# A change to a kernel

A Trainium2 kernel in raw Bass. Each change is traced through the code before it is run; then its result is given, and at the end why.

## The inputs

From the reference program:

~~~python
D_MODEL = 2048
BATCH = 1
SEQ = 256
DEPTH = 1
MLA_HEADS = 16
MLA_QK_DIM = 128
MLA_V_DIM = 128
MLA_Q_RANK = 512
MLA_KV_RANK = 256
IDX_HEADS = 16
IDX_DIM = 64
IDX_TOPK_MAX = 256
Q_BLOCK = 128
GLA_HEADS = 4
GLA_KEY_DIM = D_MODEL // 2
GLA_VAL_DIM = D_MODEL
GLA_GATE_RANK = 16
GLA_GATE_TAU = 16.0
GLA_CHUNK = 64
FFN_HIDDEN = -(-8 * D_MODEL // (3 * 256)) * 256
N_MIXERS = 2
DEEPNORM_ALPHA = (2 * DEPTH) ** 0.25
DEEPNORM_BETA = (8 * DEPTH) ** -0.25
NORM_EPS = 1e-5
kernel_name = "hybrid_dsa_gla_deepnorm"
_drawn_inputs = setup_inputs
def setup_inputs(seed: int = 0) -> dict:
    key = jax.random.key(seed)
    ks = iter(jax.random.split(key, 64))
    def nrm(shape, scale):
        return jax.random.normal(next(ks), shape, jnp.float32) * scale
    def gain(n):
        return 1.0 + nrm((n,), 0.02)
    D, F = D_MODEL, FFN_HIDDEN
    beta = DEEPNORM_BETA
    inp = {"x": nrm((BATCH, SEQ, D), 1.0)}
    inp["l0_w_in"] = nrm((D, MLA_Q_RANK + MLA_KV_RANK + IDX_DIM + IDX_HEADS), D ** -0.5)
    inp["l0_q_norm"] = gain(MLA_Q_RANK)
    inp["l0_kv_norm"] = gain(MLA_KV_RANK)
    inp["l0_w_uq"] = nrm((MLA_Q_RANK, MLA_HEADS * MLA_QK_DIM), MLA_Q_RANK ** -0.5)
    inp["l0_w_qidx"] = nrm((MLA_Q_RANK, IDX_HEADS * IDX_DIM), MLA_Q_RANK ** -0.5)
    inp["l0_w_uk"] = nrm((MLA_HEADS, MLA_QK_DIM, MLA_KV_RANK), MLA_KV_RANK ** -0.5)
    inp["l0_w_uv"] = nrm((MLA_HEADS, MLA_KV_RANK, MLA_V_DIM), MLA_KV_RANK ** -0.5)
    inp["l0_w_out"] = nrm((MLA_HEADS * MLA_V_DIM, D), beta * (MLA_HEADS * MLA_V_DIM) ** -0.5)
    inp["l0_ln1_g"] = gain(D)
    inp["l0_ln1_b"] = nrm((D,), 0.02)
    inp["l0_ffn_gate"] = nrm((D, F), D ** -0.5)
    inp["l0_ffn_up"] = nrm((D, F), D ** -0.5)
    inp["l0_ffn_down"] = nrm((F, D), beta * F ** -0.5)
    inp["l0_ln2_g"] = gain(D)
    inp["l0_ln2_b"] = nrm((D,), 0.02)
    inp["l1_w_in"] = nrm((D, 2 * GLA_KEY_DIM + 2 * GLA_VAL_DIM + GLA_GATE_RANK), D ** -0.5)
    inp["l1_w_gk_up"] = nrm((GLA_GATE_RANK, GLA_KEY_DIM), GLA_GATE_RANK ** -0.5)
    inp["l1_b_gk"] = nrm((GLA_KEY_DIM,), 0.1)
    inp["l1_head_norm"] = gain(GLA_VAL_DIM // GLA_HEADS)
    inp["l1_w_out"] = nrm((GLA_VAL_DIM, D), beta * GLA_VAL_DIM ** -0.5)
    inp["l1_ln1_g"] = gain(D)
    inp["l1_ln1_b"] = nrm((D,), 0.02)
    inp["l1_ffn_gate"] = nrm((D, F), D ** -0.5)
    inp["l1_ffn_up"] = nrm((D, F), D ** -0.5)
    inp["l1_ffn_down"] = nrm((F, D), beta * F ** -0.5)
    inp["l1_ln2_g"] = gain(D)
    inp["l1_ln2_b"] = nrm((D,), 0.02)
    return inp
def setup_inputs(seed=0):
    import zlib
    import numpy as np
    out = dict(_drawn_inputs(seed))
    spreads = {}
    factors = {'l0_q_norm': 5.219,
     'l0_kv_norm': 8.0,
     'l0_ln1_g': 2.674,
     'l0_ln1_b': 2.734,
     'l0_ln2_g': 2.791,
     'l0_ln2_b': 2.75}
    for name, (base, spread) in spreads.items():
        noise = np.random.default_rng([zlib.crc32(name.encode()), seed]).standard_normal(out[name].shape)
        drawn = base * np.exp(spread * noise) if base else spread * noise
        out[name] = __import__('jax').numpy.asarray(drawn.astype(out[name].dtype))
    for name, factor in factors.items():
        out[name] = (out[name] * factor).astype(out[name].dtype)
    return out
~~~

## The kernel

This version passes the check below. Parts that the changes do not touch are left out, as marked.

~~~python
from contextlib import ExitStack
import numpy as np
import concourse.bass as bass
from concourse import mybir
F32 = mybir.dt.float32
F32R = mybir.dt.float32r
ACT = mybir.ActivationFunctionType
ALU = mybir.AluOpType
AX = mybir.AxisListType
P = 128
D = 2048
S = 256
TOK = S // P
KD = D // P
# ... lines 15 to 18 left out
HEADS = 16
# ... lines 20 to 22 left out
KF = FFN // P
# ... lines 24 to 31 left out
GROUPS = HEADS // GH
# ... lines 33 to 36 left out
RAW_ELEMS = 2048
HALF = RAW_ELEMS // 2
RING = 4
R_IN = 0
X_BLOCKS = (0, 2)
IN_BLOCKS = (1, 3, 4, 5, 6, 7, 8, 9)
R_QIDX = 10
R_GROUP = 12
# ... lines 45 to 50 stand in the diff
M_GROUP = M_QIDX + IDX_HEADS * IDX_DIM // P
M_PER_GROUP = 2 * GH + TOK
M_OUT = M_GROUP + GROUPS * M_PER_GROUP
M_DOWN = M_OUT + KD
def ring_index(v):
    x_before = sum(1 for b in X_BLOCKS for h in (0, 1) if 2 * b + h < v)
    return v - x_before
def layer_kernel(nc, a):
    ctx = ExitStack()
    with ctx:
        def sb(name, shape, dt=F32):
            return ctx.enter_context(nc.sbuf_tensor(name, shape, dt))
        def sem(name):
            return ctx.enter_context(nc.semaphore(name))
        raw = sb("raw", [P, RING, RAW_ELEMS])
        w_hi = sb("w_hi", [P, RING, HALF], F32R)
        w_lo = sb("w_lo", [P, RING, HALF], F32R)
        base_a = nc.sbuf_base
        act_t = sb("act_t", [P, KD, 2, S], F32R)
        base_r = nc.sbuf_base
        hid_t = sb("hid_t", [P, KF, 2, S], F32R)
        xn = sb("xn", [P, TOK, D])
        ident = sb("ident", [P, P])
        low = sb("low", [P, 2, S])
        comb = sb("comb", [P, 2, S])
# ... lines 76 to 82 stand in the diff
            def place(name, shape, dt=F32):
                t = nc.alloc_sbuf_tensor_at(name, shape, dt, offset=offset[0])
                offset[0] += int(np.prod(shape[1:])) * 4
                return t
            return place
# ... lines 88 to 96 left out
        o_t = place("o_t", [P, HEADS, 2, S], F32R)
# ... lines 98 to 106 left out
        prob_t = place("prob_t", [P, 2, KEYS])
        sq = place("sq", [P, Q_RANK])
        rms_g = place("rms_g", [P, KQ + KV])
        ln1_rows = at(base_r + (KF * 2 * S - 2 * D) * 4)("ln1_rows", [P, 2, D])
        ln2_rows = at(base_a)("ln2_rows", [P, 2, D])
# ... lines 112 to 122 stand in the diff
        acc = ctx.enter_context(nc.psum_tensor("acc", [P, 4, 512], F32))
# ... lines 124 to 129 stand in the diff
        ln2_rows_full = sem("ln2_rows_full")
        out_done = sem("out_done")
        hi_done = sem("hi_done")
        lo_done = sem("lo_done")
        pe_used = sem("pe_used")
# ... lines 135 to 138 left out
        rms_inv = sem("rms_inv")
# ... lines 140 to 161 left out
        pv_full = sem("pv_full")
        o_hi = sem("o_hi")
        o_lo = sem("o_lo")
# ... lines 165 to 168 left out
        var_done = sem("var_done")
        sqrt_done = sem("sqrt_done")
        rstd_done = sem("rstd_done")
        xhat_done = sem("xhat_done")
        xt_full = sem("xt_full")
# ... lines 174 to 179 stand in the diff
        ffn_sig = sem("ffn_sig")
        ffn_hid = sem("ffn_hid")
        ffn_hi = sem("ffn_hi")
        ffn_lo = sem("ffn_lo")
        x1_step = sem("x1_step")
# ... lines 185 to 193 left out
        w_out_rows, w_gu_rows, w_down_rows = flat("w_out"), flat("w_gu"), flat("w_down")
        def used_out(tile, half):
            return (pe_used, KD + tile + 1) if half == 0 else (acc_full, M_OUT + tile + 1)
        def used_ffn(tile, j):
            return (pe_used, 2 * KD + 3 * tile + j + 1) if j < 3 else (ffn_full, tile + 1)
        def used_down(tile, j):
            return (pe_used, 2 * KD + 3 * KF + 7 * tile + j + 1) if j < 7 else (acc_full, M_DOWN + tile + 1)
        def used_static(v):
            if v < 2 * R_QIDX:
                return pe_used, sum(1 for b in IN_BLOCKS for h in (0, 1) if 2 * b + h <= v)
            if v < 2 * R_GROUP:
                return acc_full, 2 * (v - 2 * R_QIDX) + 2
            if v < 2 * R_OUT:
                g, j = divmod(v - 2 * R_GROUP, 4)
                return acc_full, M_GROUP + g * M_PER_GROUP + (2, 4, 8, 10)[j]
# ... lines 209 to 217 stand in the diff
                    row = a["ln_rows"][first + n:first + n + 1, :].broadcast_to([P, D])
                    sp.dma_start(dst[:, n, :], row).then_inc(full, 16)
            for r in range(R_QIDX):
                if r in X_BLOCKS:
                    load(r, r % RING, RAW_ELEMS, a["x_t"][X_BLOCKS.index(r)], first=r < RING)
                else:
                    load(r, r % RING, 2 * W_IN, a["w_in"][in_raw[r]], first=r < RING)
            for n in range(2):
                load(R_QIDX + n, (R_QIDX + n) % RING, RAW_ELEMS, a["w_qidx"][n])
            for g in range(GROUPS):
                r = R_GROUP + 2 * g
                load(r, r % RING, RAW_ELEMS, a["w_uq"][g])
                load(r + 1, (r + 1) % RING, RAW_ELEMS, a["w_ukv"][g])
                if g == 0:
                    sp.dma_start(xn[:], a["x"].rearrange("(t p) d -> p t d", p=P)).then_inc(xn_full, 16)
            with sp.Fori(0, KD // RING) as i:
                for j in range(RING):
                    load(R_OUT + i * RING + j, j, RAW_ELEMS, w_out_rows[bass.ds((i * RING + j) * P, P), :])
            sp.wait_ge(pv_full, HEADS)
# ... lines 237 to 243 stand in the diff
            rows(ln2_rows, 2, ln2_rows_full)
            with sp.Fori(1, KD) as i:
                for j in range(RING):
                    load(R_DOWN + i * RING + j, j, 11 * P, w_down_rows[bass.ds((i * RING + j) * P, P), :])
            for c in range(4):
                for t in range(TOK):
                    sp.wait_ge(y_done, 2 * c + t + 1)
                    sp.dma_start(a["out"][t * P:(t + 1) * P, c * 512:(c + 1) * 512],
                                 xn[:, t, c * 512:(c + 1) * 512]).then_inc(out_done, 16)
# ... lines 253 to 258 stand in the diff
                if half == 0:
                    act.wait_ge(raw_full[r % RING], 16 * (r // RING + 1))
                if r in X_BLOCKS:
                    k0 = 8 * X_BLOCKS.index(r) + 4 * half
                    src = raw[:, r % RING, half * HALF:(half + 1) * HALF].rearrange("p (k s) -> p k s", s=S)
                    act.activation(act_t[:, k0:k0 + 4, 0, :], src, ACT.Copy).then_inc(hi_done, 1)
# ... lines 265 to 269 left out
                n = W_IN if r < R_QIDX else HALF
                act.activation(w_hi[:, w % RING, 0:n], raw[:, r % RING, half * n:(half + 1) * n],
                               ACT.Copy).then_inc(hi_done, 1)
            def take_low(m):
                act.wait_ge(acc_full, m + 1)
# ... lines 275 to 284 stand in the diff
                               accum_out=ssq[:, 2 * t:2 * t + 1]).then_inc(ssq_done, 1)
                act.wait_ge(ssq_done, 2 * t + 1)
                act.activation(sq[:, 0:KV_RANK], acc[:, 2 * t + 1, 0:KV_RANK], ACT.Square,
                               accum_out=ssq[:, 2 * t + 1:2 * t + 2]).then_inc(ssq_done, 1)
                act.wait_ge(ssq_done, 2 * t + 2)
            act.wait_ge(rms_var, 2)
            act.activation(rms_v, rstd4, ACT.Sqrt).then_inc(rms_sqrt, 1)
            for t in range(TOK):
                c = Q_RANK + KV_RANK
                act.activation(proj[:, t, c:c + IDX_DIM], acc[:, 2 * t + 1, KV_RANK:KV_RANK + IDX_DIM],
                               ACT.Copy).then_inc(proj_done, 1)
# ... lines 296 to 302 stand in the diff
            act.wait_ge(rms_full, 16)
            act.wait_ge(const_full, 16)
            for n in range(KQ + KV):
                act.wait_ge(proj_t, (n | 1) + 1)
                dst = cq_t[:, n, 0, :] if n < KQ else ckv_t[:, n - KQ, 0, :]
                act.activation(dst, tp[:, n // 2, (n % 2) * S:(n % 2 + 1) * S], ACT.Copy,
                               scale=rms_g[:, n:n + 1]).then_inc(c_hi, 1)
            act.wait_ge(proj_t, KQ + KV + 1)
            act.activation(kidx_t[:], tp[:, 3, 0:S], ACT.Copy).then_inc(c_hi, 1)
# ... lines 312 to 317 left out
            for h in range(IDX_HEADS):
# ... lines 319 to 321 left out
                act.activation(relu[:, h % 2, :], tp[:, h % 4, 0:KEYS], ACT.Relu,
                               scale=IDX_SCALE).then_inc(relu_done, 1)
            def piece(s):
# ... lines 325 to 329 left out
                else:
                    for t in range(TOK):
                        m = m0 + 8 + t
                        act.wait_ge(acc_full, m + 1)
                        act.activation(v_n[:, g % 2, t, 0:S], acc[:, m % 4, 0:S], ACT.Copy)\
                           .then_inc(low_done, 1)
            for s in range(4):
# ... lines 337 to 348 stand in the diff
                        cols = slice(0, P) if t == 0 else slice(P, KEYS)
                        act.activation(prob[:, s % 3, cols], neg_s[:, s % 2, cols], ACT.Exp, scale=-1.0,
                                       bias=row_min[:, s % 2, t:t + 1],
                                       accum_out=row_sum[:, s % 2, t:t + 1]).then_inc(exp_done, 1)
# ... lines 353 to 355 left out
            def hi_loop(used, raw_count, half, slot, n=HALF, first=None):
                first = half * n if first is None else first
                if half == 0:
                    act.wait_ge(raw_full[slot], 16 * raw_count)
                act.wait_ge(*used)
                act.activation(w_hi[:, (2 * slot + half) % RING, 0:n], raw[:, slot, first:first + n],
                               ACT.Copy).then_inc(hi_done, 1)
            def take_low_loop(m, bank, c):
                act.wait_ge(acc_full, m + 1)
                act.wait_ge(comb_done, m - 1)
                act.activation(low[:, c, :], acc[:, bank, S:2 * S], ACT.Copy).then_inc(low_done, 1)
            def out_tile(c, i):
                tile = RING * i + c
                for half in (0, 1):
                    hi_loop(used_out(tile - 2, half), R_OUT // RING + 1 + i, half, c)
                take_low_loop(M_OUT + tile - 2, (c - 2) % 4, c % 2)
            out_tile(2, 0)
            out_tile(3, 0)
# ... lines 374 to 385 stand in the diff
                               ACT.Identity, scale=ln1_gb[:, 0, k:k + 1],
                               bias=ln1_gb[:, 1, k:k + 1]).then_inc(xt_hi, 1)
            def ffn_low_step(tile, c):
                act.wait_ge(ffn_full, tile + 1)
                act.activation(low[:], acc[:, 2 * c:2 * c + 2, S:2 * S], ACT.Copy).then_inc(ffn_low, 1)
# ... lines 391 to 393 left out
            def ffn_hi_step(tile):
                act.wait_ge(ffn_hid, tile + 1)
                act.activation(hid_flat[:, bass.ds(tile * 2 * S, S)], hid[:], ACT.Copy).then_inc(ffn_hi, 1)
            def ffn_tile(c, i, older=True):
                tile = 2 * i + c
                for j in range(4):
                    hi_loop(used_ffn(tile - 1, j), R_FFN // RING + 1 + i, j % 2, 2 * c + j // 2)
                    if j == 0 and older:
                        ffn_silu_step(tile - 2)
                    if j == 1 and older:
                        ffn_hi_step(tile - 2)
                ffn_low_step(tile - 1, 1 - c)
            ffn_tile(1, 0, older=False)
            with act.Fori(1, KF // 4) as i:
                ffn_tile(0, i)
                ffn_tile(1, i)
            act.wait_ge(x1_step, 16)
            with act.Fori(KF // 4, KF // 2) as i:
                ffn_tile(0, i)
                ffn_tile(1, i)
            def down_half(j, i):
                used = used_down(i, j - 4) if j >= 4 else \
                    used_ffn(KF - 1, j) if isinstance(i, int) and i == 0 else used_down(i - 1, j + 4)
                hi_loop(used, R_DOWN // RING + 1 + i, j % 2, j // 2,
                        n=DOWN_K[j] * P, first=(j % 2) * DOWN_K[0] * P)
# ... lines 419 to 428 left out
            def down_tile(c, i):
                for j in range(8):
                    down_half(j, 2 * i + c)
                    if j == 3:
                        take_low_loop(M_DOWN + 2 * i + c - 1, 1 - c, 1 - c)
            down_tile(1, 0)
            with act.Fori(1, KD // 2) as i:
# ... lines 436 to 441 stand in the diff
            for c in range(4):
                for t in range(TOK):
                    piece_ = xn[:, t, c * 512:(c + 1) * 512]
                    act.activation(piece_, piece_, ACT.Identity, scale=ln_r[:, t:t + 1],
                                   bias=ln_nmr[:, t:t + 1]).then_inc(y_norm, 1)
        @block.vector
        def _(dve):
            def lo_static(v):
                r, half = divmod(v, 2)
                dve.wait_ge(hi_done, v + 1)
                if r in X_BLOCKS:
                    k0 = 8 * X_BLOCKS.index(r) + 4 * half
                    src = raw[:, r % RING, half * HALF:(half + 1) * HALF].rearrange("p (k s) -> p k s", s=S)
                    dve.tensor_tensor(act_t[:, k0:k0 + 4, 1, :], src, act_t[:, k0:k0 + 4, 0, :],
                                      ALU.subtract).then_inc(lo_done, 1)
                    return
                w = ring_index(v)
                n = W_IN if r < R_QIDX else HALF
                dve.tensor_tensor(w_lo[:, w % RING, 0:n], raw[:, r % RING, half * n:(half + 1) * n],
                                  w_hi[:, w % RING, 0:n], ALU.subtract).then_inc(lo_done, 1)
            def combine(m, dst):
                dve.wait_ge(low_done, m + 1)
                dve.tensor_tensor(dst, acc[:, m % 4, 0:S], low[:, m % 2, :], ALU.add).then_inc(comb_done, 1)
            for v in range(2 * R_QIDX + 2):
                lo_static(v)
            dve.wait_ge(ssq_done, 4)
            for n, width in enumerate((Q_RANK, KV_RANK)):
# ... lines 469 to 476 stand in the diff
            for n in range(KQ + KV):
                dve.wait_ge(c_hi, (n | 1) + 1)
                hi_, lo_ = (cq_t[:, n, 0, :], cq_t[:, n, 1, :]) if n < KQ else \
                    (ckv_t[:, n - KQ, 0, :], ckv_t[:, n - KQ, 1, :])
                dve.scalar_tensor_tensor(out=lo_, in0=tp[:, n // 2, (n % 2) * S:(n % 2 + 1) * S],
                                         scalar=rms_g[:, n:n + 1], in1=hi_, op0=ALU.mult,
                                         op1=ALU.subtract).then_inc(c_lo, 1)
# ... lines 484 to 491 left out
            for h in range(IDX_HEADS):
                dve.wait_ge(relu_done, h + 1)
                for t, cols in blocks:
                    w_idx = proj[:, t, w0 + h:w0 + h + 1]
                    if h == 0:
                        dve.tensor_scalar(score[:, cols], relu[:, 0, cols], w_idx, None, ALU.mult)\
                           .then_inc(score_step, 1)
                    else:
                        dve.wait_ge(score_step, 2 * (h - 1) + t + 1)
                        dve.scalar_tensor_tensor(out=score[:, cols], in0=relu[:, h % 2, cols], scalar=w_idx,
                                                 in1=score[:, cols], op0=ALU.mult, op1=ALU.add)\
# ... lines 503 to 518 left out
            for n in range(TOPK // 8):
                src = score if n == 0 else work
                if n > 0:
                    dve.wait_ge(top_step, 4 * n)
                for t, cols in blocks:
                    dve.max(top8[:, t, :], src[:, cols]).then_inc(top_step, 1)
                for t, cols in blocks:
                    dve.wait_ge(top_step, 4 * n + t + 1)
                    dve.match_replace(work[:, cols], top8[:, t, :], src[:, cols], TAKEN).then_inc(top_step, 1)
                if n % 2 == 0:
                    piece(n // 2)
                else:
                    lo_static(2 * R_GROUP + 4 + n // 2)
            dve.wait_ge(top_step, 4 * (TOPK // 8))
            dve.tensor_tensor(key_bias[:], work[:], score[:], ALU.is_equal).then_inc(bias_raw, 1)
            dve.wait_ge(bias_raw, 1)
# ... lines 535 to 540 stand in the diff
                                             scalar=-ATTN_SCALE, in1=key_bias[:], op0=ALU.mult,
                                             op1=ALU.add).then_inc(neg_done, 1)
                    if s >= 1:
                        dve.wait_ge(exp_done, 2 * s)
                        dve.reciprocal(row_inv[:, s % 2, :], row_sum[:, (s - 1) % 2, :]).then_inc(inv_done, 1)
# ... lines 546 to 549 left out
                if s == HEADS:
                    dve.wait_ge(exp_done, 2 * s)
                    dve.reciprocal(row_inv[:, s % 2, :], row_sum[:, (s - 1) % 2, :]).then_inc(inv_done, 1)
                if 1 <= s <= HEADS:
                    dve.wait_ge(inv_done, s)
# ... lines 555 to 564 stand in the diff
                    piece(s + 4)
            def lo_loop(v, half, slot, n=HALF, first=None):
                first = half * n if first is None else first
                dve.wait_ge(hi_done, v + 1)
                h = (2 * slot + half) % RING
                dve.tensor_tensor(w_lo[:, h, 0:n], raw[:, slot, first:first + n], w_hi[:, h, 0:n],
                                  ALU.subtract).then_inc(lo_done, 1)
            def combine_loop(m, bank, c):
                dve.wait_ge(low_done, m + 1)
                dve.tensor_tensor(comb[:, c % 2, :], acc[:, bank, 0:S], low[:, c % 2, :], ALU.add)\
                   .then_inc(comb_done, 1)
            def residual(n, bank, tile):
                col = bass.ds(tile * P, P)
                dve.wait_ge(m_tp, n + 1)
                dve.scalar_tensor_tensor(out=xn[:, :, col], in0=xn[:, :, col], scalar=ALPHA,
                                         in1=tp[:, bank, 0:S].rearrange("p (t s) -> p t s", t=TOK),
                                         op0=ALU.mult, op1=ALU.add).then_inc(res_done, 1)
                dve.wait_ge(res_done, n + 1)
                for t in range(TOK):
                    dve.bn_stats(stats[:, t, bass.ds(tile * 6, 6)], xn[:, t, col]).then_inc(stat_done, 1)
            dve.wait_ge(xn_full, 16)
            def out_tile(c, i, with_residual=True):
                tile = RING * i + c
                for half in (0, 1):
                    lo_loop(2 * R_OUT + 2 * tile + half, half, c)
                combine_loop(M_OUT + tile - 2, (c - 2) % 4, c)
                if with_residual:
                    residual(tile - 3, (c - 3) % 4, tile - 3)
            out_tile(2, 0, with_residual=False)
            out_tile(3, 0)
# ... lines 595 to 605 stand in the diff
                for t in range(TOK):
                    dve.bn_aggr(mean_var[:, 2 * t:2 * t + 2], stats[:, t, :])\
                       .then_inc(aggr_done, 1)
                dve.wait_ge(aggr_done, TOK * which)
                dve.tensor_scalar(ln_v, mean_var[:, 1:4:2], EPS, None, ALU.add).then_inc(var_done, 1)
                dve.wait_ge(sqrt_done, which)
                dve.reciprocal(ln_r, ln_s).then_inc(rstd_done, 1)
                dve.wait_ge(rstd_done, which)
            row_stats(1)
            for c in range(4):
                for t in range(TOK):
                    part = xn[:, t, c * 512:(c + 1) * 512]
# ... lines 618 to 631 stand in the diff
            def ffn_mul(tile):
                dve.wait_ge(ffn_sig, tile + 1)
                dve.tensor_tensor(hid[:], sig[:], comb[:, 1, :], ALU.mult).then_inc(ffn_hid, 1)
            def ffn_lo_step(tile):
                dve.wait_ge(ffn_hi, tile + 1)
                dve.tensor_tensor(hid_flat[:, bass.ds(tile * 2 * S + S, S)], hid[:],
                                  hid_flat[:, bass.ds(tile * 2 * S, S)], ALU.subtract).then_inc(ffn_lo, 1)
            def ffn_tile(c, i, older=True):
                tile = 2 * i + c
                for j in range(4):
                    lo_loop(2 * R_FFN + 4 * tile + j, j % 2, 2 * c + j // 2)
                    if j == 0 and older:
                        ffn_mul(tile - 2)
                    if j == 1 and older:
                        ffn_lo_step(tile - 2)
                ffn_combine(tile - 1, 1 - c)
            ffn_tile(1, 0, older=False)
            with dve.Fori(1, KF // 4) as i:
                ffn_tile(0, i)
                ffn_tile(1, i)
            dve.wait_ge(x1_step, 16)
            with dve.Fori(KF // 4, KF // 2) as i:
                ffn_tile(0, i)
                ffn_tile(1, i)
            def down_half(j, i):
                lo_loop(2 * R_DOWN + 8 * i + j, j % 2, j // 2, n=DOWN_K[j] * P, first=(j % 2) * DOWN_K[0] * P)
# ... lines 658 to 667 left out
            def down_tile(c, i):
                prev = 2 * i + c - 1
                for j in range(8):
                    down_half(j, 2 * i + c)
                    if j == 3:
                        combine_loop(M_DOWN + prev, 1 - c, 1 - c)
                    if j == 6:
                        residual(KD + prev, 1 - c, prev)
# ... lines 676 to 679 left out
            combine_loop(M_DOWN + KD - 1, 1, 1)
            residual(2 * KD - 1, 1, KD - 1)
            row_stats(2)
            dve.wait_ge(ln2_rows_full, 32)
            dve.scalar_tensor_tensor(out=ln_nmr, in0=mean_var[:, 0:4:2], scalar=-1.0, in1=ln_r,
                                     op0=ALU.mult, op1=ALU.mult).then_inc(nmr_done, 1)
            for c in range(4):
                for t in range(TOK):
                    part = xn[:, t, c * 512:(c + 1) * 512]
                    dve.wait_ge(y_norm, 2 * c + t + 1)
                    dve.tensor_tensor(part, part, ln2_rows[:, 0, c * 512:(c + 1) * 512], ALU.mult)\
                       .then_inc(y_gain, 1)
# ... lines 692 to 697 stand in the diff
                               pattern=[[-1, P]], channel_multiplier=1).then_inc(ident_done, 1)
            blocks = ((0, slice(0, P), P), (1, slice(P, KEYS), S))
            pool.wait_ge(score_step, 2 * IDX_HEADS)
            for t, cols, n in blocks:
                pool.affine_select(out=score[:, cols], in_=score[:, cols], compare_op=ALU.is_ge,
                                   fill=NOT_CAUSAL, base=t * P, pattern=[[-1, n]], channel_multiplier=1)\
                    .then_inc(score_masked, 1)
            pool.wait_ge(bias_raw, 2)
            for t, cols, n in blocks:
                pool.affine_select(out=key_bias[:, cols], in_=key_bias[:, cols], compare_op=ALU.is_ge,
# ... lines 708 to 718 stand in the diff
                for t in range(TOK):
                    part = xn[:, t, c * 512:(c + 1) * 512]
                    pool.tensor_tensor(part, part, ln1_rows[:, 0, c * 512:(c + 1) * 512], ALU.mult)\
                        .then_inc(x1_step, 1)
                    n += 1
                    pool.wait_ge(x1_step, n)
                    pool.tensor_tensor(part, part, ln1_rows[:, 1, c * 512:(c + 1) * 512], ALU.add)\
# ... lines 726 to 728 left out
            for c in range(4):
                for t in range(TOK):
                    part = xn[:, t, c * 512:(c + 1) * 512]
                    pool.wait_ge(y_gain, 2 * c + t + 1)
                    pool.tensor_tensor(part, part, ln2_rows[:, 1, c * 512:(c + 1) * 512], ALU.add)\
                        .then_inc(y_done, 1)
        @block.tensor
        def _(pe):
            def pair(bank, w, e0, rhs, start, stop):
                wh = w_hi[:, w, e0:e0 + P]
                wl = w_lo[:, w, e0:e0 + P]
                if start:
                    pe.matmul(acc[:, bank, :], wh, rhs, start=True, stop=False)
                    return pe.matmul(acc[:, bank, 0:S], wl, rhs[:, 0, :], start=False, stop=False,
                                     skip_group_check=True)
                pe.matmul(acc[:, bank, 0:S], wl, rhs[:, 0, :], start=False, stop=False, skip_group_check=True)
                return pe.matmul(acc[:, bank, :], wh, rhs, start=False, stop=stop)
            spans = ((0, 0, Q_RANK), (1, Q_RANK, W_IN))
            for k in range(KD):
                v = 2 * IN_BLOCKS[k // 2] + k % 2
                w = ring_index(v) % RING
                pe.wait_ge(lo_done, v + 1)
                for t in range(TOK):
                    for x_part, w_part in ((0, w_hi), (0, w_lo), (1, w_hi)):
                        for b, c0, c1 in spans:
                            last = pe.matmul(acc[:, 2 * t + b, 0:c1 - c0],
                                             act_t[:, k, x_part, t * P:(t + 1) * P], w_part[:, w, c0:c1],
                                             start=(k == 0 and x_part == 0 and w_part is w_hi),
                                             stop=(k == KD - 1 and x_part == 1))
                last.then_inc(pe_used, 1)
            pe.wait_ge(ident_done, 2)
            pe.wait_ge(proj_done, 8)
            for n in range(KQ + KV + 1):
                for t in range(TOK):
                    last = pe.transpose(tp[:, n // 2, (n % 2) * S + t * P:(n % 2) * S + (t + 1) * P],
                                        proj[:, t, n * P:(n + 1) * P], ident[:])
                last.then_inc(proj_t, 1)
            def project(v, tiles, kts, act_tiles, m0):
                w = ring_index(v) % RING
                pe.wait_ge(lo_done, v + 1)
                for n in range(tiles):
# ... lines 770 to 772 left out
                    for k in range(kts):
                        last = pair(m % 4, w, (n * kts + k) * P, act_tiles[:, k, :, :], k == 0, k == kts - 1)
                    last.then_inc(acc_full, 1)
            pe.wait_ge(c_hi, KQ + KV + 1)
            pe.wait_ge(c_lo, KQ + KV)
            for half in range(4):
                project(2 * R_QIDX + half, 2, KQ, cq_t, M_QIDX + 2 * half)
            for h in range(IDX_HEADS):
# ... lines 781 to 784 left out
                for t, c0, n in ((0, 0, P), (1, P, S)):
                    last = pe.matmul(tp[:, h % 4, c0:c0 + n], qidx_t[rows, h // 2, t * P:(t + 1) * P],
                                     kidx_t[rows, 0:n], start=True, stop=True)
                last.then_inc(logits_full, 1)
            def piece(s):
# ... lines 790 to 796 left out
                else:
                    w = ring_index(v) % RING
                    pe.wait_ge(lo_done, v + 1)
                    for t in range(TOK):
                        m = m0 + 2 * GH + t
                        pe.wait_ge(comb_done, m - 3)
                        steps = [(k, x, wp) for k in range(KV) for x, wp in ((0, w_hi), (0, w_lo), (1, w_hi))]
                        for n, (k, x, wp) in enumerate(steps):
                            last = pe.matmul(acc[:, m % 4, :], ckv_t[:, k, x, t * P:(t + 1) * P],
                                             wp[:, w, k * 512:(k + 1) * 512], start=(n == 0),
                                             stop=(n == len(steps) - 1))
                        last.then_inc(acc_full, 1)
# ... lines 809 to 811 left out
            for s in range(HEADS + 3):
                if s < HEADS:
# ... lines 814 to 817 left out
                    for t, c0, n in ((0, 0, P), (1, P, S)):
                        last = pe.matmul(tp[:, s % 2, c0:c0 + n], q_t[:, g % 2, h, t * P:(t + 1) * P],
                                         k_t[:, g % 2, h, 0:n], start=True, stop=True)
                    last.then_inc(qk_full, 1)
                if s + 4 < HEADS:
                    piece(s + 4)
                if 2 <= s < HEADS + 2:
# ... lines 825 to 828 left out
                    for n in range(KEYS // P):
                        last = pe.transpose(tp[:, 2, n * P:(n + 1) * P], prob[:, u % 3, n * P:(n + 1) * P],
                                            ident[:])
                    last.then_inc(pt_full, 1)
                if s >= 3:
# ... lines 834 to 836 left out
                    if u >= 1:
                        pe.wait_ge(o_lo, u)
# ... lines 839 to 841 left out
                    pe.matmul(tp[:, 3, c0:c0 + P], v_h[0], prob_t[:, u % 2, 0:P], start=True, stop=True)
                    pe.matmul(tp[:, 3, c0 + P:c0 + S], v_h[0], prob_t[:, u % 2, P:2 * P], start=True, stop=False)
                    pe.matmul(tp[:, 3, c0 + P:c0 + S], v_h[1], prob_t[:, u % 2, 2 * P:3 * P], start=False,
                              stop=True).then_inc(pv_full, 1)
            def turn(n, bank, c):
                for t in range(TOK):
                    last = pe.transpose(tp[:, bank, t * P:(t + 1) * P], comb[:, c, t * P:(t + 1) * P], ident[:])
                last.then_inc(m_tp, 1)
            pe.wait_ge(o_lo, HEADS)
            def out_tile(c, i, prev=True):
                tile = RING * i + c
                pe.wait_ge(comb_done, M_OUT + tile - 3)
                for half in (0, 1):
                    pe.wait_ge(lo_done, 2 * R_OUT + 2 * tile + half + 1)
                    for n in range(8):
                        k = 8 * half + n
                        last = pair(c, (2 * c + half) % RING, n * P, o_t[:, k, :, :], k == 0, k == KD - 1)
                    last.then_inc(*((pe_used, 1) if half == 0 else (acc_full, 1)))
                if prev:
                    pe.wait_ge(comb_done, M_OUT + tile)
# ... lines 862 to 873 left out
            pe.wait_ge(comb_done, M_OUT + KD)
            turn(KD - 1, 3, 1)
            for k in range(KD):
                if k % 4 == 0:
                    pe.wait_ge(xhat_done, 2 * (k // 4) + 2)
                if k % 2 == 0 and k >= 8:
                    pe.wait_ge(xt_hi, k - 6)
                    pe.wait_ge(xt_val, k - 6)
                for t in range(TOK):
# ... lines 883 to 889 stand in the diff
                for j in range(4):
# ... lines 891 to 901 stand in the diff
                ffn_tile(1, i)
            def down_tile(c, i, first=False, second=False):
                tile = 2 * i + c
                if first:
# ... lines 906 to 911 left out
                for j in range(8):
                    pe.wait_ge(lo_done, 2 * R_DOWN + 8 * tile + j + 1)
                    if first and j in (0, 7):
                        pe.wait_ge(ffn_lo, KF if j == 7 else KF - 2)
                    for n in range(DOWN_K[j]):
                        last = pair(c, j % RING, n * P, hid_t[:, k, :, :], k == 0, k == KF - 1)
                        k += 1
                    last.then_inc(*((pe_used, 1) if j < 7 else (acc_full, 1)))
                    if j == 2 and not first:
# ... lines 921 to 924 left out
            down_tile(0, 0, first=True)
# ... lines 926 to 932 left out
def kernel(**inputs):
# ... lines 934 to 961 left out
    for name, value in arrays.items():
        value = np.ascontiguousarray(value)
        feed["in_" + name] = value
        aps[name] = nc.dram_tensor("in_" + name, value.shape, mybir.dt.from_np(value.dtype),
# ... lines 966 to 970 left out
~~~

## The check

Each version is built for the chip and then run in the instruction-level simulator with its race detector on. The run must end, and the outputs must be finite and agree with the reference within bounds. A version can fail by a data race, a semaphore race, a deadlock, NaN or inf, wrong values, a read of memory that it has not written, or a refusal by the build. The simulator fills memory that was never written with NaN and refuses most reads of bytes that still belong to an earlier tile. The race detector takes semaphore waits and drains, with what follows from them, as order. Queue order serves between TensorE's matmuls and transposes, except in the row-tile case below; on another engine it does not order a compute instruction's write after an earlier compute instruction's read, whatever the distance. It also counts as data races, when nothing orders them, two engines on one PSUM bank and 32-partition quadrant, reads included; two matmuls from different row tiles of one tiling mode into one bank and quadrant; and two Pool instructions in which different Q7 cores both read or both write the same 16 partitions, the cores being counted from each operand's start partition. A wait on an engine's compute instruction covers its earlier compute instructions. Most reads of SBUF or PSUM bytes last written under another tensor's name are refused, padding included.

## Change 1, to the kernel above

~~~diff
--- before.py
+++ after.py
@@ -45,6 +45,7 @@
 R_OUT = R_GROUP + 2 * GROUPS
 R_FFN = R_OUT + KD
 R_DOWN = R_FFN + 2 * KF
+POOL_LO = (1, 5, 9, 13)
 DOWN_K = (6, 5) * 4
 X_HALVES = 2 * len(X_BLOCKS)
 M_QIDX = 0
@@ -76,7 +77,7 @@
         sig = sb("sig", [P, S])
         hid = sb("hid", [P, S])
         stats = sb("stats", [P, TOK, KD * 6])
-        small = sb("small", [P, 24])
+        small = sb("small", [P, 28])
         ln1_gb = sb("ln1_gb", [P, 2, KD])
         def at(base):
             offset = [base]
@@ -112,11 +113,13 @@
         ssq = small[:, 0:4]
         rms_v = small[:, 4:8]
         rstd4 = small[:, 8:12]
+        rms_r = small[:, 24:28]
         mean_var = small[:, 12:16]
         ln_v = small[:, 16:18]
         ln_s = small[:, 18:20]
         ln_r = small[:, 20:22]
         ln_nmr = small[:, 22:24]
+        table_in = sb("table_in", [P, 2])
         row_min = sb("row_min", [P, 2, TOK])
         row_sum = sb("row_sum", [P, 2, TOK])
         row_inv = sb("row_inv", [P, 2, TOK])
@@ -124,6 +127,7 @@
         tp = ctx.enter_context(nc.psum_tensor("tp", [P, 4, 512], F32))
         raw_full = [sem(f"raw_full{i}") for i in range(RING)]
         const_full = sem("const_full")
+        table_set = sem("table_set")
         rms_full = sem("rms_full")
         xn_full = sem("xn_full")
         ln1_rows_full = sem("ln1_rows_full")
@@ -174,6 +178,7 @@
         xt_hi = sem("xt_hi")
         xt_val = sem("xt_val")
         xt_lo = sem("xt_lo")
+        xt_lo_pool = sem("xt_lo_pool")
         ffn_full = sem("ffn_full")
         ffn_low = sem("ffn_low")
         ffn_comb = sem("ffn_comb")
@@ -209,9 +214,9 @@
             return used_out(*divmod(v - 2 * R_OUT, 2))
         @block.sync
         def _(sp):
-            def load(r, slot, dst_elems, src, first=False):
+            def load(r, slot, dst_elems, src, first=False, late=0):
                 if not first:
-                    sp.wait_ge(lo_done, 2 * r - 6)
+                    sp.wait_ge(lo_done, 2 * r - 6 + late)
                 sp.dma_start(raw[:, slot, 0:dst_elems], src).then_inc(raw_full[slot], 16)
             def rows(dst, first, full):
                 for n in range(2):
@@ -237,7 +242,8 @@
             rows(ln1_rows, 0, ln1_rows_full)
             with sp.Fori(0, KF // 2) as i:
                 for j in range(RING):
-                    load(R_FFN + i * RING + j, j, RAW_ELEMS, w_gu_rows[bass.ds((i * RING + j) * P, P), :])
+                    load(R_FFN + i * RING + j, j, RAW_ELEMS, w_gu_rows[bass.ds((i * RING + j) * P, P), :],
+                         late=1)
             for n in range(RING):
                 load(R_DOWN + n, n, 11 * P, a["w_down"][n])
             sp.wait_ge(ffn_full, KF)
@@ -253,6 +259,7 @@
             sp.wait_ge(out_done, 16 * 8)
         @block.scalar
         def _(act):
+            act.wait_ge(table_set, 1)
             act.dma_start(ln1_gb[:], a["ln1_gb_t"]).then_inc(const_full, 16)
             def hi_static(v):
                 r, half = divmod(v, 2)
@@ -275,10 +282,13 @@
                 if m >= 2:
                     act.wait_ge(comb_done, m - 1)
                 act.activation(low[:, m % 2, :], acc[:, m % 4, S:2 * S], ACT.Copy).then_inc(low_done, 1)
+            def load_table(func):
+                act.activation(table_in[:, 1:2], table_in[:, 0:1], func)
             for v in range(2 * R_QIDX):
                 hi_static(v)
             hi_static(2 * R_QIDX)
             hi_static(2 * R_QIDX + 1)
+            load_table(ACT.Sqrt)
             act.wait_ge(pe_used, KD)
             for t in range(TOK):
                 act.activation(sq[:, 0:Q_RANK], acc[:, 2 * t, :], ACT.Square,
@@ -296,7 +306,7 @@
                 act.activation(proj[:, t, c + IDX_DIM:c + 2 * IDX_DIM + IDX_HEADS],
                                acc[:, 2 * t + 1, KV_RANK:KV_RANK + IDX_DIM + IDX_HEADS],
                                ACT.Copy).then_inc(proj_done, 1)
-            act.wait_ge(rms_inv, 1)
+            act.wait_ge(rms_inv, 4)
             for t in range(TOK):
                 act.activation(proj[:, t, Q_RANK:Q_RANK + KV_RANK], acc[:, 2 * t + 1, 0:KV_RANK], ACT.Copy,
                                scale=rstd4[:, 2 * t + 1:2 * t + 2]).then_inc(proj_done, 1)
@@ -337,12 +347,12 @@
                 piece(s)
                 hi_static(2 * R_GROUP + 4 + s)
             for s in range(HEADS + 4):
+                if s >= 4:
+                    act.wait_ge(pv_full, s - 3)
+                    act.activation(o_t[:, s - 4, 0, :], tp[:, 3, 0:S], ACT.Copy).then_inc(o_hi, 1)
                 if 3 <= s < HEADS + 3:
                     act.wait_ge(pt_full, s - 2)
                     act.activation(prob_t[:, (s - 3) % 2, :], tp[:, 2, 0:KEYS], ACT.Copy).then_inc(pt_done, 1)
-                if s >= 4:
-                    act.wait_ge(pv_full, s - 3)
-                    act.activation(o_t[:, s - 4, 0, :], tp[:, 3, 0:S], ACT.Copy).then_inc(o_hi, 1)
                 if s < HEADS:
                     for t in range(TOK):
                         act.wait_ge(min_done, 2 * s + t + 1)
@@ -374,12 +384,21 @@
             with act.Fori(1, KD // RING) as i:
                 for c in range(RING):
                     out_tile(c, i)
-            for c in range(2):
-                for half in (0, 1):
-                    hi_loop(used_out(KD - 2 + c, half), R_FFN // RING + 1, half, c)
-                take_low_loop(M_OUT + KD - 2 + c, 2 + c, c)
+            def hi_first(j):
+                if j < 2:
+                    act.wait_ge(raw_full[j], 16 * (R_FFN // RING + 1))
+                act.wait_ge(*used_out(KD - 2 + j // 2, j % 2))
+                act.activation(w_hi[:, j, :], raw[:, j % 2, (j // 2) * HALF:(j // 2 + 1) * HALF],
+                               ACT.Copy).then_inc(hi_done, 1)
+            hi_first(0)
+            hi_first(1)
+            take_low_loop(M_OUT + KD - 2, 2, 0)
+            take_low_loop(M_OUT + KD - 1, 3, 1)
+            load_table(ACT.Sqrt)
             act.wait_ge(var_done, 1)
             act.activation(ln_s, ln_v, ACT.Sqrt).then_inc(sqrt_done, 1)
+            hi_first(2)
+            hi_first(3)
             for k in range(KD):
                 act.wait_ge(xt_full, (k | 1) + 1)
                 act.activation(act_t[:, k, 0, :], tp[:, (k // 2) % 4, (k % 2) * S:(k % 2 + 1) * S],
@@ -436,6 +455,7 @@
                 down_tile(0, i)
                 down_tile(1, i)
             take_low_loop(M_DOWN + KD - 1, 1, 1)
+            load_table(ACT.Sqrt)
             act.wait_ge(var_done, 2)
             act.activation(ln_s, ln_v, ACT.Sqrt).then_inc(sqrt_done, 1)
             act.wait_ge(nmr_done, 1)
@@ -469,8 +489,16 @@
                 dve.tensor_scalar(rstd4[:, n:4:2], ssq[:, n:4:2], 1.0 / width, EPS, ALU.mult, ALU.add)\
                    .then_inc(rms_var, 1)
             dve.wait_ge(rms_sqrt, 1)
-            dve.reciprocal(rstd4, rms_v).then_inc(rms_inv, 1)
+            dve.reciprocal(rms_r, rms_v).then_inc(rms_inv, 1)
             dve.wait_ge(rms_inv, 1)
+            dve.tensor_tensor(rms_v, rms_r, rms_r, ALU.mult).then_inc(rms_inv, 1)
+            dve.wait_ge(rms_inv, 2)
+            dve.scalar_tensor_tensor(out=rms_v, in0=rms_v, scalar=-0.5, in1=rstd4, op0=ALU.mult,
+                                     op1=ALU.mult).then_inc(rms_inv, 1)
+            dve.wait_ge(rms_inv, 3)
+            dve.scalar_tensor_tensor(out=rstd4, in0=rms_v, scalar=1.5, in1=rms_r, op0=ALU.add,
+                                     op1=ALU.mult).then_inc(rms_inv, 1)
+            dve.wait_ge(rms_inv, 4)
             for t in range(TOK):
                 dve.tensor_scalar(proj[:, t, 0:Q_RANK], acc[:, 2 * t, :], rstd4[:, 2 * t:2 * t + 1], None,
                                   ALU.mult).then_inc(proj_done, 1)
@@ -535,6 +563,10 @@
             dve.tensor_scalar(key_bias[:], key_bias[:], MASKED, None, ALU.mult).then_inc(bias_raw, 1)
             dve.wait_ge(bias_done, 2)
             for s in range(HEADS + 4):
+                if s >= 4:
+                    dve.wait_ge(o_hi, s - 3)
+                    dve.tensor_tensor(o_t[:, s - 4, 1, :], tp[:, 3, 0:S], o_t[:, s - 4, 0, :],
+                                      ALU.subtract).then_inc(o_lo, 1)
                 if s < HEADS:
                     dve.wait_ge(qk_full, s + 1)
                     dve.scalar_tensor_tensor(out=neg_s[:, s % 2, :], in0=tp[:, s % 2, 0:KEYS],
@@ -555,10 +587,6 @@
                     for t, cols in blocks:
                         dve.tensor_scalar(prob[:, (s - 1) % 3, cols], prob[:, (s - 1) % 3, cols],
                                           row_inv[:, s % 2, t:t + 1], None, ALU.mult).then_inc(prob_done, 1)
-                if s >= 4:
-                    dve.wait_ge(o_hi, s - 3)
-                    dve.tensor_tensor(o_t[:, s - 4, 1, :], tp[:, 3, 0:S], o_t[:, s - 4, 0, :],
-                                      ALU.subtract).then_inc(o_lo, 1)
                 if 1 <= s <= HEADS - 4:
                     lo_static(2 * R_GROUP + 7 + s)
                 if s + 4 < HEADS:
@@ -595,11 +623,16 @@
             with dve.Fori(1, KD // RING) as i:
                 for c in range(RING):
                     out_tile(c, i)
-            for c in range(2):
-                for half in (0, 1):
-                    lo_loop(2 * (R_FFN + c) + half, half, c)
-                combine_loop(M_OUT + KD - 2 + c, 2 + c, c)
-                residual(KD - 3 + c, (KD - 3 + c) % 4, KD - 3 + c)
+            def lo_first(j):
+                dve.wait_ge(hi_done, 2 * R_FFN + j + 1)
+                dve.tensor_tensor(w_lo[:, j, :], raw[:, j % 2, (j // 2) * HALF:(j // 2 + 1) * HALF],
+                                  w_hi[:, j, :], ALU.subtract).then_inc(lo_done, 1)
+            lo_first(0)
+            residual(KD - 3, (KD - 3) % 4, KD - 3)
+            lo_first(1)
+            combine_loop(M_OUT + KD - 2, 2, 0)
+            combine_loop(M_OUT + KD - 1, 3, 1)
+            residual(KD - 2, (KD - 2) % 4, KD - 2)
             residual(KD - 1, (KD - 1) % 4, KD - 1)
             def row_stats(which):
                 dve.wait_ge(stat_done, TOK * KD * which)
@@ -618,14 +651,27 @@
                     dve.tensor_scalar(part, part, mean_var[:, 2 * t:2 * t + 1], ln_r[:, t:t + 1],
                                       ALU.subtract, ALU.mult).then_inc(xhat_done, 1)
             vals = (low, comb)
-            for k in range(KD):
+            def value(k):
                 dve.wait_ge(xt_hi, (k | 1) + 1)
                 if k >= 4:
-                    dve.wait_ge(xt_lo, k - 3)
+                    dve.wait_ge(xt_lo_pool, len([u for u in POOL_LO if u <= k - 4]))\
+                        if k - 4 in POOL_LO else None
                 dve.tensor_scalar(vals[(k // 2) % 2][:, k % 2, :],
                                   tp[:, (k // 2) % 4, (k % 2) * S:(k % 2 + 1) * S],
                                   ln1_gb[:, 0, k:k + 1], ln1_gb[:, 1, k:k + 1], ALU.mult, ALU.add)\
-                   .then_inc(xt_val, 1)
+                    .then_inc(xt_val, 1)
+            def value_lo(k):
+                if k not in POOL_LO:
+                    dve.wait_ge(xt_val, k + 1)
+                    dve.tensor_tensor(act_t[:, k, 1, :], vals[(k // 2) % 2][:, k % 2, :], act_t[:, k, 0, :],
+                                      ALU.subtract).then_inc(xt_lo, 1)
+            for k in range(0, KD, 2):
+                value(k)
+                value(k + 1)
+                value_lo(k)
+                value_lo(k + 1)
+                if k in (6, 8):
+                    lo_first(k // 2 - 1)
             def ffn_combine(tile, c):
                 dve.wait_ge(ffn_low, tile + 1)
                 dve.tensor_tensor(comb[:], acc[:, 2 * c:2 * c + 2, 0:S], low[:], ALU.add).then_inc(ffn_comb, 1)
@@ -692,6 +738,7 @@
         @block.gpsimd
         def _(pool):
             pool.dma_start(rms_g[:], a["rms_g_t"]).then_inc(rms_full, 16)
+            pool.memset(table_in[:], 1.0).then_inc(table_set, 1)
             pool.memset(ident[:], 0.0).then_inc(ident_done, 1)
             pool.wait_ge(ident_done, 1)
             pool.affine_select(out=ident[:], in_=ident[:], compare_op=ALU.not_equal, fill=1.0, base=0,
@@ -708,11 +755,11 @@
                                    fill=MASKED, base=t * P, pattern=[[-1, n]], channel_multiplier=1)\
                     .then_inc(bias_done, 1)
             vals = (low, comb)
-            for k in range(KD):
+            for k in POOL_LO:
                 pool.wait_ge(xt_hi, k + 1)
                 pool.wait_ge(xt_val, k + 1)
                 pool.tensor_tensor(act_t[:, k, 1, :], vals[(k // 2) % 2][:, k % 2, :], act_t[:, k, 0, :],
-                                   ALU.subtract).then_inc(xt_lo, 1)
+                                   ALU.subtract).then_inc(xt_lo_pool, 1)
             pool.wait_ge(ln1_rows_full, 32)
             n = 0
             for c in range(4):
@@ -883,7 +930,18 @@
                     c0 = (k % 2) * S + t * P
                     last = pe.transpose(tp[:, (k // 2) % 4, c0:c0 + P], xn[:, t, k * P:(k + 1) * P], ident[:])
                 last.then_inc(xt_full, 1)
-            def ffn_tile(c, i, first=False):
+            def first_tile():
+                for n in range(2):
+                    for j in (2 * n, 2 * n + 1):
+                        pe.wait_ge(lo_done, 2 * R_FFN + j + 1)
+                    for k in range(8 * n, 8 * n + 8):
+                        pe.wait_ge(xt_lo, len([u for u in range(k + 1) if u not in POOL_LO]))
+                        pe.wait_ge(xt_lo_pool, len([u for u in POOL_LO if u <= k])) if k in POOL_LO else None
+                        for j in (2 * n, 2 * n + 1):
+                            last = pair(j % 2, j, (k % 8) * P, act_t[:, k, :, :], k == 0, k == KD - 1)
+                            if k % 8 == 7:
+                                last.then_inc(*((pe_used, 1) if j < 3 else (ffn_full, 1)))
+            def ffn_tile(c, i):
                 tile = 2 * i + c
                 if not (isinstance(i, int) and i == 0):
                     pe.wait_ge(ffn_comb, tile - 1)
@@ -891,11 +949,9 @@
                     pe.wait_ge(lo_done, 2 * R_FFN + 4 * tile + j + 1)
                     for n in range(8):
                         k = 8 * (j % 2) + n
-                        if first:
-                            pe.wait_ge(xt_lo, k + 1)
                         last = pair(2 * c + j // 2, j, n * P, act_t[:, k, :, :], k == 0, k == KD - 1)
                     last.then_inc(*((pe_used, 1) if j < 3 else (ffn_full, 1)))
-            ffn_tile(0, 0, first=True)
+            first_tile()
             ffn_tile(1, 0)
             with pe.Fori(1, KF // 2) as i:
                 ffn_tile(0, i)
~~~

### Trace

1. The hunks, in order.
- `POOL_LO = (1, 5, 9, 13)`.
- `small` grows to 28 columns; `rms_r` takes 24:28; new `table_in` [P,2]; semaphores `table_set`, `xt_lo_pool`.
- `load` gains `late`; the w_gu loop passes `late=1`.
- ACT waits `table_set`; `load_table` writes `table_in[:,1:2]` three times without an increment.
- `rms_inv` wait goes from 1 to 4; DVE adds a Newton step.
- In attention, the `o_t` hi and lo pieces move to the head of each trip.
- The first FFN tile gets `hi_first`, `lo_first`, `first_tile`, with another half order.
- `value`/`value_lo` on DVE; Pool keeps only the k of `POOL_LO`.

2. Newton step. With r≈v^-1/2: `rms_v = r*r`, then `(rms_v * -0.5) * rstd4`, where `rstd4` holds v, giving -0.5·v·r². Then (that + 1.5)·r. This is the correct refinement. Does writing `rms_v` race with ACT's Sqrt write of it? `dve.wait_ge(rms_sqrt, 1)` orders it. `rstd4`, read by ACT Sqrt, is rewritten after the same wait. Each stage has its `rms_inv` wait, to 4, and ACT waits 4. `rms_inv` has one incrementing engine. Closed.

3. `load_table`. Are the repeated ACT writes of `table_in[:,1:2]` with no wait between them a write-write race on one engine? The check says that outside TensorE queue order does not order a write after an earlier read; it speaks of reads. Between the first and second loads ACT waits on many things, for example `acc_full` for work that depends on later ACT instructions. A wait on an engine's compute instruction covers its earlier compute instructions, so ACT's later `ssq_done` increment, which ACT itself waits for (`act.wait_ge(ssq_done, 2 * t + 1)`), covers the first load. The second is covered through `sqrt_done` and DVE's `xhat_done` to PE to `xt_full`. The column read, 0, is set by Pool's memset under `table_set`, waited at ACT's start. It never changes. Closed.

4. Attention move. In trip s, ACT now does the o_hi copy for u=s-4 before the `pt_done` copy for s-3. Could this deadlock? PE at trip s' issues, when s'>=3, PV for u=s'-3, which raises `pv_full` to s'-2. ACT at s needs `pv_full` s-3, so PE trip s-1, whose PV needs `pt_done` for s-4, set in ACT trip s-1. PE trip s-1 also needs the transposes for u=s-3, which need `prob_done` from DVE trip s-2, and QK s-1 into `tp[:, (s-1)%2]`. Those come from DVE and ACT trips at or before s-1, and so does `o_lo`: PV u=s-4 waits `o_lo` for s-4 items, set in DVE trip s-1 at its head. PE's `piece(s+3)` in trip s-1 needs `comb_done` and `lo_done`, fed by ACT and DVE pieces in trips up to s-1. Some of these lines are left out; no producer's trip index is higher than the consumer's, so moving the o piece earlier likely needs only PE trip s-1 complete. DVE likewise: `o_hi` s-3 is the head of ACT trip s. ACT trip s-1's end needs DVE trip s-1's `min_done`, also earlier. Does piece s+3 on PE wait something from ACT trip s? The piece of trip s-1 on ACT follows in the same trip; the left-out lines 353 to 355 hold it, and it is not visible to differ. The old order put o after `neg_s` work in DVE trip s, so `qk_full` s+1 needed PE trip s; the new order only loosens. No cycle appears.

5. The `raw` ring. Tile 0's w_gu rows are r = R_FFN + 0 and R_FFN + 1, R_FFN = R_OUT+16. With GROUPS from 16 heads, R_OUT = 12+2·GROUPS, taken as a multiple of 4 as `R_OUT // RING` needs. Old order: v=2r+half, j: raw slot j//2, half j%2. The new order is `raw[:, j % 2, (j // 2) * HALF...]` to `w_hi[:, j]`. So j=0 slot 0 half 0, j=1 slot 1 half 0, j=2 slot 0 half 1, j=3 slot 1 half 1. Slot 0 is gate and slot 1 up, since `pair(2*c + j//2, ...)` used bank 0 for slot 0 and bank 1 for slot 1; the new `pair(j % 2, j, ...)` matches, with k from 0-7 for j<2 and 8-15 for j≥2. Correct.

6. `late=1`. Reloading slot 0 with r=R_FFN+4 waits `lo_done` ≥ 2(R_FFN+4)-6+1 = 2R_FFN+3. Slot 0's last reader is now `lo_first(2)`, the (2R_FFN+3)th increment. Good. Slot 1: 2R_FFN+5 ≥ 2R_FFN+4, good. For the first trip, r=R_FFN+0 waits 2R_FFN-5, one later than needed; available from tile KD-2's earlier halves. Does the last-reader argument cover `raw` reads by ACT too? `hi_done` precedes `lo_done`. In general r waits 2(r-4)+3; the increment of the next row's first half must not need row r: it needs only r-3, loaded earlier. The last w_gu load waits on row r-3's first half. Fine. R_DOWN loads wait the normal count.

7. `w_hi` slot reuse. `hi_first(j)` writes slot j and waits `used_out(14 + j//2, j%2)`: tile 14 (c=2) uses slots 0,1 by `(2 * c + half) % RING`, tile 15 uses 2,3. Matches. `w_lo[j]` is ordered through `hi_done`. Next, `ffn_tile(1, 0)` on ACT uses `used_ffn(0, j)`: `pe_used` 2KD+j+1. PE's `first_tile` increments, per n, at k%8==7 for j=2n then 2n+1: order 0,1,2 on `pe_used` and 3 on `ffn_full`. Before it `pe_used` = KD + KD = 2KD. Good. The increment for j sits on that j's last matmul, k=7 or 15.

8. PE's out-phase and deadlock. ACT: `hi_first(0)`, `hi_first(1)` need tile 14 done, then `take_low_loop(M_OUT+14, 2, 0)` and (15, 3, 1). The latter waits `comb_done` ≥ M_OUT+14, i.e. tile 13's combine, and `low[:,1]` is free. DVE: `lo_first(0)`, `residual(13)`, `lo_first(1)`, then both combines. `comb[:,1]` of tile 15 overwrites tile 13's, read by `turn(13)`; `residual(13)` waits `m_tp` 14. `comb[:,0]` overwrites tile 12, whose residual came in the loop's last trip. Does PE reach turn(13) without combine(14)? PE `out_tile(15)` does its matmuls behind `comb_done` ≥ M_OUT+12 and then `comb_done` ≥ M_OUT+15, so `prev` turns tile 14 by count; tile 13's turn belongs to `out_tile(14)`, which needs M_OUT+14, tile 13's combine, done in DVE's c=3 trip. So residual(13) is free of combine(14). Combine 15 needs PE tile 15, whose matmuls need `lo_done` and `comb_done` ≥ M_OUT+12. Turn(15) then waits KD. Closed.

9. The transposed part. `tp` bank (k//2)%4 for k≥8 is rewritten after `xt_hi` and `xt_val` k-6: k=8 waits 2, values 0 and 1. DVE: value(0), value(1), lo(0). value(k) waits `xt_hi` (k|1)+1. ACT's `hi_first(2)`, before its copies, waits only tile 15's uses, already met. DVE `lo_first(2)` at k=6 waits `hi_done` 2R_FFN+3, met. `vals` overwrites: value(4) replaces k=0's slot, read by DVE `value_lo(0)`. Queue order on DVE does not cover a write after a read, so which wait does? `value_lo(2)` waits `xt_val` 3, an increment of value(2), which follows lo(0) on DVE and so covers it. For value(6), `value_lo(4)` waits `xt_val` 5, covering lo(2) and lo(3). Value(5) overwrites k=1's slot, read by Pool, behind `xt_lo_pool` 1; values 9 and 13 wait 2 for k=5, and 3 for k=9. Closed.

10. PE's `first_tile` counts: k=0 waits `xt_lo` 1; k=1 `xt_lo` 1 and pool 1; k=13 pool 4; k=15 `xt_lo` 12. DVE emits 12 `xt_lo` and Pool 4. Halves n=1 wait `lo_done` 2R_FFN+4, from `lo_first(3)` at k=8, which hangs on nothing PE does later. ACT's later overwrite of `low` waits `ffn_full` 1, after all lows. Closed.

11. The removed part of Pool's loop carried waits: the old loop ended with `xt_hi` and `xt_val` 16. What follows on Pool is `pool.wait_ge(ln1_rows_full, 32)`, then in-place `pool.tensor_tensor(part, part, ln1_rows[:, 0, ...])` on `xn[:, t, c*512:(c+1)*512]`. PE transposes read `xn[:, t, k * P:(k + 1) * P]`. Trip c=3 writes columns 1536 to 2047, the k=12..15 blocks. Are transposes 14 and 15 ordered before it?

12. Pool's last trip is k=13: `xt_hi` 14 and `xt_val` 14. ACT's copy 13 waited `xt_full` (13|1)+1 = 14, so transposes 0..13 are covered; value(13) waits `xt_hi` 14, no more. PE's transposes for k=14, 15 (columns 1792:2048) wait `xt_hi` 8 and 9 at most and increment `xt_full` to 15 and 16, on which Pool has no wait. `ln1_rows_full` comes from SP's DMAs, which do not follow these transposes. `x1_step` is Pool's own count. So Pool's c=3 writes of `xn[:, 0, 1536:2048]` and t=1 are unordered with PE's reads of the last two blocks. For c=0..2 the blocks end at k=11 and are covered.

13. Weighing. The Newton step, the half reorder, the ring and the slot reuse all close. The one open pair is Pool's in-place scale of `xn` against transposes 14 and 15. Six earlier Pool parts would likely delay it past the reads, so values may well come out right, but the detector goes by order from waits or drains and not by distance. The forecast is a data race on `xn`.

Verdict before the run: it fails with a data race (chance of passing: 7 in 100).

### Result

The version failed with a data race.

~~~text
RaceCondition: Single-core race (core 0)
WRITE(xn) without proper synchronization with prior op READ(xn) which is PE instruction #1243, but this WRITE is only synchronized with PE instructions through #1242.
Prior Instruction I-4108 :  PE Matmult wait:S[xt_val]>=8 out=[dt.float32@tp_set+1536:[[2048, 128], [1, 128]]] in=[dt.float32@ident_set:[[128, 128], [1, 128]], dt.float32@xn_set+1792:[[4096, 128], [1, 128]]] start_tensor_calc=True stop_tensor_calc=True is_transpose=True tile_size=(128, 128) tile_position=(0, 0) 
Current Instruction I-2627 :  PL TensorTensor out=[dt.float32@xn_set+1536:[[4096, 128], [1, 512]]] in=[dt.float32@xn_set+1536:[[4096, 128], [1, 512]], dt.float32@ln1_rows_68_set+1536:[[4096, 128], [1, 512]]] op=AluOpType.mult  update:S[x1_step]++1
~~~

## Trying a fix

Steps 11 and 12 hold. `xn_set+1792` with `wait:S[xt_val]>=8` is transpose k=14, t=0. The write at `xn_set+1536`, 512 wide, is Pool's c=3, t=0 multiply, ordered only through PE #1242 because `for k in POOL_LO:` ends at 13.

~~~diff
--- before.py
+++ after.py
@@ -761,4 +761,5 @@
                 pool.tensor_tensor(act_t[:, k, 1, :], vals[(k // 2) % 2][:, k % 2, :], act_t[:, k, 0, :],
                                    ALU.subtract).then_inc(xt_lo_pool, 1)
+            pool.wait_ge(xt_full, KD)
             pool.wait_ge(ln1_rows_full, 32)
             n = 0
~~~

`xt_full` reaches KD only with the last transpose, so the wait covers both blocks 14 and 15 for every in-place Pool write. PE alone raises it, once per k. No deadlock follows: transposes 14 and 15 need `xt_hi` and `xt_val` at most 9, which Pool's earlier subtractions already allow. The remaining risk is a second fault in the reordered first tile or the unsignalled `table_in` writes; their printed counts close. Chance of passing: 88 in 100.

The patched version passed the check.

The run confirms that `pe.transpose` 14 and 15 were the missing order and shows no second fault; the patched version was not run on a chip. The wait cures the fault. It stands before c=0, though only the c=3 parts need it, so the overlap of Pool's first six parts with those two transposes is given up. Nothing of change 1 is undone. The try's "their printed counts close" does not fit `table_in`: `load_table` has no increment, and its writes are ordered by the later waits that step 3 names.

## Why change 1 failed

The deciding rule, that order between two engines must come from semaphore waits or drains and what follows from them, is the check's; the Trainium skill's architecture overview likewise says that engines run in parallel and that unsynchronised access is a real hazard. Before the change, Pool's loop over all k ended with `xt_hi` and `xt_val` at 16, and ACT's copy 15 waits `xt_full` 16, so every transpose came before the in-place gain.

On a chip (not run), nothing forbids harm, but PE needs only `xt_val` 8 for k=14 while Pool needs 14 and then does six parts first. Whether a chip would ever show wrong data is not settled.

The trace in hindsight. Steps 11 and 12 decided it, down to transpose 14.

- Step 4, "the new order only loosens", is false: DVE's `neg_s` work now queues behind `dve.wait_ge(o_hi, s - 3)`, and ACT's `pt_done` copy behind `pv_full`.
- Step 6, "tile KD-2's earlier halves", is false: `lo_done` 2R_FFN-5 is the first half of row R_FFN-3, tile KD-3.
- Step 12, "wait `xt_hi` 8 and 9 at most", is false: k=14 waits 8, and odd k=15 has no such wait of its own. The try's "at most 9" should be 8 for the same reason; its conclusion stands.

None of these touches the finding. Step 4 leaned on left-out lines, and step 5 took R_OUT as a multiple of 4. The patched version passed the check with the attention move, ring order and `late=1` kept, which settles those doubts for the simulator only.

To carry over. When a loop that waits on every index is cut to a subset, take its last remaining wait values and check whether they still cover every access by another engine that the instructions after the loop conflict with. Here these were the reads of a buffer that the same engine overwrites next.
